# Prompt-attention value product moved from bank 6 to a spare column range of bank 5, with prompt scores issued one step earlier

A Trainium2 kernel in raw Bass, reviewed for correctness before it was run.

## The reference

~~~python
import math
import jax
import jax.numpy as jnp
from jax import lax
import numpy as np
D_MODEL = 1024
BATCH = 1
SEQ = 512
DEPTH = 1
DEC_BATCH = 8
DEC_SEQ = 4
PAST_LEN = 2048
PAGE_SIZE = 128
N_HEADS = 8
HEAD_DIM = 64
D_ATTN = N_HEADS * HEAD_DIM
MOBA_BLOCK = 256
MOBA_TOPK = 3
Q_BLOCK = 128
N_GROUPS = 8
D_SGU = 512
GROUP_DIM = D_SGU // N_GROUPS
CHUNK = 128
N_BUCKETS = 32
MAX_DISTANCE = 128
EPS = 1e-6
LN_EPS = 1e-5
SPLIT_POINTS = (D_ATTN, 2 * D_ATTN, 3 * D_ATTN, 4 * D_ATTN, 4 * D_ATTN + D_SGU, 4 * D_ATTN + 2 * D_SGU, 4 * D_ATTN + 3 * D_SGU, 4 * D_ATTN + 3 * D_SGU + D_MODEL)
D_IN_PROJ = 4 * D_ATTN + 3 * D_SGU + 2 * D_MODEL
kernel_name = 'hybrid_moba_gmlp_decode_step'
def rmsnorm(x, g):
    xf = x.astype(jnp.float32)
    y = xf * lax.rsqrt(jnp.mean(xf * xf, axis=-1, keepdims=True) + EPS)
    return (y * g.astype(jnp.float32)).astype(x.dtype)
def layernorm(x, g, b):
    xf = x.astype(jnp.float32)
    mu = jnp.mean(xf, axis=-1, keepdims=True)
    var = jnp.mean(jnp.square(xf - mu), axis=-1, keepdims=True)
    y = (xf - mu) * lax.rsqrt(var + LN_EPS)
    return (y * g.astype(jnp.float32) + b.astype(jnp.float32)).astype(x.dtype)
def rel_bucket(dist):
    max_exact = N_BUCKETS // 2
    d = jnp.maximum(dist, 0)
    df = jnp.maximum(d, 1).astype(jnp.float32)
    log_b = max_exact + (jnp.log(df / max_exact) / math.log(MAX_DISTANCE / max_exact) * (N_BUCKETS - max_exact)).astype(jnp.int32)
    return jnp.where(d < max_exact, d, jnp.minimum(log_b, N_BUCKETS - 1))
def mixer_inputs(x, norm_g, w_in, ln_g, ln_b):
    b, s = x.shape[0], x.shape[1]
    h = rmsnorm(x, norm_g)
    proj = jnp.einsum('bsd,de->bse', h, w_in)
    q, k, v, g_a, u, v_s, g_b, m_a, m_b = jnp.split(proj, SPLIT_POINTS, axis=-1)
    q = q.reshape(b, s, N_HEADS, HEAD_DIM)
    k = k.reshape(b, s, N_HEADS, HEAD_DIM)
    v = v.reshape(b, s, N_HEADS, HEAD_DIM)
    u = jax.nn.gelu(u)
    v_s = layernorm(jax.nn.gelu(v_s), ln_g, ln_b)
    return q, k, v, g_a, u, v_s, g_b, m_a, m_b
def merge_branches(x, attn, sgu, g_a, g_b, m_a, m_b, w_pa, w_pb, w_o):
    b, s = x.shape[0], x.shape[1]
    y_a = attn.reshape(b, s, D_ATTN) * jax.nn.silu(g_a)
    y_b = sgu * jax.nn.silu(g_b)
    mixed = jax.nn.sigmoid(m_a) * jnp.einsum('bse,ed->bsd', y_a, w_pa) + jax.nn.sigmoid(m_b) * jnp.einsum('bse,ed->bsd', y_b, w_pb)
    return x + jnp.einsum('bsd,de->bse', mixed, w_o)
def moba_prompt(q, k, v, rel_table):
    b, s = q.shape[0], q.shape[1]
    n_blk = -(-s // MOBA_BLOCK)
    n_qb = s // Q_BLOCK
    pad = n_blk * MOBA_BLOCK - s
    kb = jnp.pad(k, ((0, 0), (0, pad), (0, 0), (0, 0))).reshape(b, n_blk, MOBA_BLOCK, N_HEADS, HEAD_DIM).transpose(0, 3, 1, 2, 4)
    vb = jnp.pad(v, ((0, 0), (0, pad), (0, 0), (0, 0))).reshape(b, n_blk, MOBA_BLOCK, N_HEADS, HEAD_DIM).transpose(0, 3, 1, 2, 4)
    k_mean = jnp.mean(kb.astype(jnp.float32), axis=3)
    q_pos = jnp.arange(s)
    q_blk = q_pos // MOBA_BLOCK
    gate = jnp.einsum('bshd,bhnd->bhsn', q.astype(jnp.float32), k_mean)
    gate = jnp.where(jnp.arange(n_blk)[None, :] < q_blk[:, None], gate, -jnp.inf)
    n_sel = min(MOBA_TOPK, n_blk)
    _, sel = lax.top_k(gate, n_sel)
    valid = sel < q_blk[None, None, :, None]
    def to_items(a):
        return a.reshape(b, N_HEADS, n_qb, Q_BLOCK, n_sel).transpose(0, 2, 1, 3, 4).reshape(b * n_qb, N_HEADS, Q_BLOCK, n_sel)
    q_items = q.reshape(b * n_qb, Q_BLOCK, N_HEADS, HEAD_DIM)
    b_idx = jnp.repeat(jnp.arange(b), n_qb)
    qb_idx = jnp.tile(jnp.arange(n_qb), b)
    table_t = rel_table.T.astype(jnp.float32)
    offs = jnp.arange(MOBA_BLOCK)
    h_ar = jnp.arange(N_HEADS)[:, None, None]
    scale = HEAD_DIM ** -0.5
    n_k_sel = n_sel * MOBA_BLOCK
    def step(args):
        q_i, sel_i, valid_i, bi, qbi = args
        kb_i = kb[bi]
        vb_i = vb[bi]
        pos_i = qbi * Q_BLOCK + jnp.arange(Q_BLOCK)
        own = (qbi * Q_BLOCK) // MOBA_BLOCK
        k_sel = kb_i[h_ar, sel_i].astype(jnp.float32)
        v_sel = vb_i[h_ar, sel_i].astype(jnp.float32)
        k_own = lax.dynamic_index_in_dim(kb_i, own, axis=1, keepdims=False).astype(jnp.float32)
        v_own = lax.dynamic_index_in_dim(vb_i, own, axis=1, keepdims=False).astype(jnp.float32)
        qf = q_i.astype(jnp.float32) * scale
        sel_pos = sel_i[..., None] * MOBA_BLOCK + offs
        own_pos = own * MOBA_BLOCK + offs
        s_sel = jnp.einsum('qhd,hqnkd->hqnk', qf, k_sel) + table_t[h_ar[..., None], rel_bucket(pos_i[None, :, None, None] - sel_pos)]
        s_sel = jnp.where(valid_i[..., None], s_sel, -jnp.inf).reshape(N_HEADS, Q_BLOCK, n_k_sel)
        s_own = jnp.einsum('qhd,hkd->hqk', qf, k_own) + table_t[:, rel_bucket(pos_i[:, None] - own_pos[None, :])]
        s_own = jnp.where(own_pos[None, None, :] <= pos_i[None, :, None], s_own, -jnp.inf)
        p = jax.nn.softmax(jnp.concatenate([s_sel, s_own], axis=-1), axis=-1)
        out = jnp.einsum('hqk,hqkd->qhd', p[..., :n_k_sel], v_sel.reshape(N_HEADS, Q_BLOCK, n_k_sel, HEAD_DIM)) + jnp.einsum('hqk,hkd->qhd', p[..., n_k_sel:], v_own)
        return out.astype(q.dtype)
    out = lax.map(step, (q_items, to_items(sel), to_items(valid), b_idx, qb_idx))
    return out.reshape(b, s, N_HEADS, HEAD_DIM)
def moba_sample(q, k, v, cache_k, cache_v, layer, page_table, rel_table):
    db, t = q.shape[0], q.shape[1]
    n_pages = page_table.shape[1]
    past = n_pages * PAGE_SIZE
    ppb = MOBA_BLOCK // PAGE_SIZE
    own = past // MOBA_BLOCK
    n_full = own
    r = past - own * MOBA_BLOCK
    q_pos = past + jnp.arange(t)
    table_t = rel_table.T.astype(jnp.float32)
    scale = HEAD_DIM ** -0.5
    qf = q.astype(jnp.float32) * scale
    offs = jnp.arange(MOBA_BLOCK)
    logit_parts = []
    k_loc, v_loc = k, v
    if r > 0:
        own_pages = page_table[:, own * ppb:]
        k_loc = jnp.concatenate([cache_k[layer, own_pages].reshape(db, r, N_HEADS, HEAD_DIM).astype(k.dtype), k], axis=1)
        v_loc = jnp.concatenate([cache_v[layer, own_pages].reshape(db, r, N_HEADS, HEAD_DIM).astype(v.dtype), v], axis=1)
    loc_pos = own * MOBA_BLOCK + jnp.arange(r + t)
    s_loc = jnp.einsum('bthd,bkhd->bhtk', qf, k_loc.astype(jnp.float32)) + table_t[:, rel_bucket(q_pos[:, None] - loc_pos[None, :])][None]
    s_loc = jnp.where(loc_pos[None, None, None, :] <= q_pos[None, None, :, None], s_loc, -jnp.inf)
    if n_full > 0:
        k_full = cache_k[layer, page_table[:, :n_full * ppb]]
        k_mean = jnp.mean(k_full.astype(jnp.float32).reshape(db, n_full, ppb * PAGE_SIZE, N_HEADS, HEAD_DIM), axis=2)
        gate = jnp.einsum('bthd,bnhd->bhtn', q.astype(jnp.float32), k_mean)
        n_sel = min(MOBA_TOPK, n_full)
        _, sel = lax.top_k(gate, n_sel)
        page_idx = sel[..., None] * ppb + jnp.arange(ppb)
        phys = page_table[jnp.arange(db)[:, None, None, None, None], page_idx]
        h6 = jnp.arange(N_HEADS)[None, :, None, None, None, None]
        rows = jnp.arange(PAGE_SIZE)
        n_k_sel = n_sel * MOBA_BLOCK
        k_sel = cache_k[layer, phys[..., None], rows, h6].reshape(db, N_HEADS, t, n_k_sel, HEAD_DIM).astype(jnp.float32)
        v_sel = cache_v[layer, phys[..., None], rows, h6].reshape(db, N_HEADS, t, n_k_sel, HEAD_DIM).astype(jnp.float32)
        sel_pos = (sel[..., None] * MOBA_BLOCK + offs).reshape(db, N_HEADS, t, n_k_sel)
        h4 = jnp.arange(N_HEADS)[None, :, None, None]
        s_sel = jnp.einsum('bthd,bhtkd->bhtk', qf, k_sel) + table_t[h4, rel_bucket(q_pos[None, None, :, None] - sel_pos)]
        p = jax.nn.softmax(jnp.concatenate([s_sel, s_loc], axis=-1), axis=-1)
        out = jnp.einsum('bhtk,bhtkd->bthd', p[..., :n_k_sel], v_sel) + jnp.einsum('bhtk,bkhd->bthd', p[..., n_k_sel:], v_loc.astype(jnp.float32))
    else:
        p = jax.nn.softmax(s_loc, axis=-1)
        out = jnp.einsum('bhtk,bkhd->bthd', p, v_loc.astype(jnp.float32))
    return out.astype(q.dtype)
def sgu_prompt(u, v_n, w_s, b_s):
    b, s = u.shape[0], u.shape[1]
    nc = s // CHUNK
    vg = v_n.reshape(b, nc, CHUNK, N_GROUPS, GROUP_DIM)
    w = jnp.tril(w_s)
    z = jnp.einsum('gts,bcsgd->bctgd', w, vg) + b_s.T[None, None, :, :, None]
    return u * z.reshape(b, s, D_SGU)
def sgu_sample(u, v_n, w_s, b_s):
    b, t = u.shape[0], u.shape[1]
    vg = v_n.reshape(b, t, N_GROUPS, GROUP_DIM)
    w = jnp.tril(w_s[:, :t, :t])
    z = jnp.einsum('gts,bsgd->btgd', w, vg) + b_s[:, :t].T[None, :, :, None]
    return u * z.reshape(b, t, D_SGU)
def setup_inputs(seed: int = 0) -> dict:
    key = jax.random.key(seed)
    ks = jax.random.split(key, 18)
    n_pages = PAST_LEN // PAGE_SIZE
    n_used = DEC_BATCH * n_pages
    n_phys = (5 * n_used) // 4
    nrm = jax.random.normal
    f32 = jnp.float32
    x_prompt = nrm(ks[0], (BATCH, SEQ, D_MODEL), f32)
    x_sample = nrm(ks[1], (DEC_BATCH, DEC_SEQ, D_MODEL), f32)
    cache_k = nrm(ks[2], (DEPTH, n_phys, PAGE_SIZE, N_HEADS, HEAD_DIM), f32)
    cache_v = nrm(ks[3], (DEPTH, n_phys, PAGE_SIZE, N_HEADS, HEAD_DIM), f32)
    page_table = jax.random.permutation(ks[4], n_phys)[:n_used].reshape(DEC_BATCH, n_pages).astype(jnp.int32)
    rel_bias = 0.5 * nrm(ks[5], (N_BUCKETS, N_HEADS), f32)
    norm_g = 1.0 + 0.1 * nrm(ks[6], (DEPTH, D_MODEL), f32)
    w_in = nrm(ks[7], (DEPTH, D_MODEL, D_IN_PROJ), f32) * D_MODEL ** -0.5
    sgu_ln_g = 1.0 + 0.1 * nrm(ks[8], (DEPTH, D_SGU), f32)
    sgu_ln_b = 0.02 * nrm(ks[9], (DEPTH, D_SGU), f32)
    w_s = nrm(ks[10], (DEPTH, N_GROUPS, CHUNK, CHUNK), f32) * CHUNK ** -0.5
    b_s = 1.0 + 0.1 * nrm(ks[11], (DEPTH, N_GROUPS, CHUNK), f32)
    w_pa = nrm(ks[12], (DEPTH, D_ATTN, D_MODEL), f32) * D_ATTN ** -0.5
    w_pb = nrm(ks[13], (DEPTH, D_SGU, D_MODEL), f32) * D_SGU ** -0.5
    w_o = nrm(ks[14], (DEPTH, D_MODEL, D_MODEL), f32) * D_MODEL ** -0.5
    final_norm_g = 1.0 + 0.1 * nrm(ks[15], (D_MODEL,), f32)
    return {'x_prompt': x_prompt, 'x_sample': x_sample, 'cache_k': cache_k, 'cache_v': cache_v,
            'page_table': page_table, 'rel_bias': rel_bias, 'norm_g': norm_g, 'w_in': w_in,
            'sgu_ln_g': sgu_ln_g, 'sgu_ln_b': sgu_ln_b, 'w_s': w_s, 'b_s': b_s,
            'w_pa': w_pa, 'w_pb': w_pb, 'w_o': w_o, 'final_norm_g': final_norm_g}
def reference(x_prompt, x_sample, cache_k, cache_v, page_table, rel_bias, norm_g, w_in, sgu_ln_g, sgu_ln_b, w_s, b_s, w_pa, w_pb, w_o, final_norm_g):
    xp, xs = x_prompt, x_sample
    k_p_rows, v_p_rows, k_s_rows, v_s_rows, sgu_rows = [], [], [], [], []
    for l in range(DEPTH):
        q, k, v, g_a, u, v_n, g_b, m_a, m_b = mixer_inputs(xp, norm_g[l], w_in[l], sgu_ln_g[l], sgu_ln_b[l])
        attn = moba_prompt(q, k, v, rel_bias)
        sgu = sgu_prompt(u, v_n, w_s[l], b_s[l])
        xp = merge_branches(xp, attn, sgu, g_a, g_b, m_a, m_b, w_pa[l], w_pb[l], w_o[l])
        k_p_rows.append(k)
        v_p_rows.append(v)
        q, k, v, g_a, u, v_n, g_b, m_a, m_b = mixer_inputs(xs, norm_g[l], w_in[l], sgu_ln_g[l], sgu_ln_b[l])
        attn = moba_sample(q, k, v, cache_k, cache_v, l, page_table, rel_bias)
        sgu = sgu_sample(u, v_n, w_s[l], b_s[l])
        xs = merge_branches(xs, attn, sgu, g_a, g_b, m_a, m_b, w_pa[l], w_pb[l], w_o[l])
        k_s_rows.append(k)
        v_s_rows.append(v)
        sgu_rows.append(v_n)
    y_prompt = rmsnorm(xp, final_norm_g)
    y_sample = rmsnorm(xs, final_norm_g)
    k_prompt_new = jnp.stack(k_p_rows)
    v_prompt_new = jnp.stack(v_p_rows)
    k_sample_new = jnp.stack(k_s_rows)
    v_sample_new = jnp.stack(v_s_rows)
    sgu_v_sample_new = jnp.stack(sgu_rows)
    return (y_prompt, y_sample, k_prompt_new, v_prompt_new, k_sample_new, v_sample_new, sgu_v_sample_new)
_drawn_inputs = setup_inputs
def setup_inputs(seed=0):
    import zlib
    import numpy as np
    out = dict(_drawn_inputs(seed))
    spreads = {}
    factors = {'cache_k': 3.185, 'cache_v': 2.94, 'sgu_ln_b': 2.893, 'b_s': 2.74}
    for name, (base, spread) in spreads.items():
        noise = np.random.default_rng([zlib.crc32(name.encode()), seed]).standard_normal(out[name].shape)
        drawn = base * np.exp(spread * noise) if base else spread * noise
        out[name] = jnp.asarray(drawn.astype(out[name].dtype))
    for name, factor in factors.items():
        out[name] = (out[name] * factor).astype(out[name].dtype)
    return out
~~~

## The kernel before

This version passed the check below.

Parts that the change does not touch are left out, as marked.

~~~python
import math
from contextlib import ExitStack
import numpy as np
import concourse.bass as bass
from concourse import mybir
F32 = mybir.dt.float32
F32R = mybir.dt.float32r
I32 = mybir.dt.int32
ALU = mybir.AluOpType
ACT = mybir.ActivationFunctionType
AX = mybir.AxisListType
P = 128
DM = 1024
SEQ = 512
NB = 8
TD = 4
NSR = NB * TD
ROWS = SEQ + NSR
HALF = ROWS // 2
KC = DM // P
NH = 8
HD = 64
DA = NH * HD
PAIRS = DA // P
PAST = 2048
PG = 128
NPG = PAST // PG
PAGES = NB * NPG
TOPK = 3
NBUCK = 32
MAXD = 128
EPS = 1e-6
LN_EPS = 1e-5
UNIT = 8.0
NEG = -1e30
GELU_C = math.sqrt(2.0 / math.pi)
GELU_S = math.sqrt(0.044715)
VLEN = 384
KR = 5
VR_ = 4
KB = 6
N_QKV = 12
T_GA, T_GMA, T_GV, T_GU, T_GB, T_GMB, T_PB, T_PA, T_WO = 12, 16, 24, 28, 32, 36, 44, 48, 52
COLUMN = (list(range(0, 12)) + list(range(12, 16)) + list(range(28, 36)) + list(range(20, 24))
          + list(range(16, 20)) + list(range(24, 28)) + list(range(36, 44)))
N_TILES = 60
GA, GB, GMA, GU, GV, GMB = 0, 4, 8, 16, 20, 16
PIECES = [(2 * i, 2 * i + 1) for i in range(6)] + [(12,), (13,), (14,), (15,)]
MIXED = [0, 2, 1, 3, 4, 6, 5, 7]
LAG = 20
CLOSE = {28: 132, 29: 133, 30: 134, 31: 137}
EXTRA = 116
STEPS = 144
# ... lines 54 to 65 left out
C_ID, C_SUM, C_OWN, C_PAIR, C_TRI, C_FLIP = 0, 128, 256, 260, 262, 326
C_KEPT = 326
C_COLS = 454
I_E15, I_ELOC, I_EVEC, I_VMASK, I_LOCM = 0, 512, 640, 1024, 1408
I_COLS = 1664
T_TRIL, T_REP, T_DIAG = 0, 128, 160
T_COLS = 192
# ... lines 73 to 112 left out
def build(nc, x_p, x_s, cache_k, cache_v, page_table, rel_bias, norm_g, w_in, ln_g, ln_b, w_s, b_s, w_pa, w_pb,
          w_o, fin_g, cst, ini, sgc, y_p, y_s, k_p, v_p, k_s, v_s, sgu_s):
    with ExitStack() as ctx:
# ... lines 116 to 123 left out
        def sem(name):
            return ctx.enter_context(nc.semaphore(name))
        x_at = top[0]
        XH = sb("XH", [P, KC, ROWS], F32R)
        XL = sb("XL", [P, KC, ROWS], F32R)
        WRAW = sb("WRAW", [P, 2, KC, 2 * P])
        WH = sb("WH", [P, 2, KC, P], F32R)
        WL = sb("WL", [P, 2, KC, P], F32R)
        kv_at = top[0]
        KRAW = sb("KRAW", [P, KR, DA])
        KT = sb("KT", [P, KB, PAIRS, P])
        v_at = top[0]
        VRAW = sb("VRAW", [P, VR_, DA])
        qk_at = top[0]
        QT = sb("QT", [P, PAIRS, ROWS])
        KTS = sb("KTS", [P, PAIRS, ROWS])
        VROW = sb("VROW", [P, 4, DA])
        TPH = sb("TPH", [P, NH, 2 * P])
        APX = sb("APX", [P, 2, SEQ])
        APT = sb("APT", [P, 2, SEQ])
        g_at = top[0]
        G = sb("G", [P, 24, ROWS])
        TG = sb("TG", [P, 2, ROWS])
        CST = sb("CST", [P, C_KEPT])
        PTB = sb("PTB", [1, PAGES], I32)
        QC = sb("QC", [P, NB, PAIRS, 32])
        LOCS = sb("LOCS", [32, NB, 32])
        B15 = at("B15", [P, P], F32, top[0] - 4 * NB * 32)[96:128, :]
        VS = sb("VS", [P, DA])
        SC = sb("SC", [P, 4 * P])
        PT = sb("PT", [P, 4, P])
        SCL = sb("SCL", [32, 32])
        PLT = sb("PLT", [P, 32])
        OTS = sb("OTS", [P, P])
        ATS = sb("ATS", [P, PAIRS, NSR])
        KP = sb("KP", [P, 2, 4])
        R = sb("R", [P, 24])
        GS = sb("GS", [P, 24])
        CM1 = sb("CM1", [P, 8, 8])
        CM2 = sb("CM2", [P, 8, 8])
        RANK = sb("RANK", [P, 8])
        SEL = sb("SEL", [P, 8])
        BMX = sb("BMX", [P, 16])
        M1 = sb("M1", [P, 1])
        NEGM = sb("NEGM", [P, 1])
        OWN = sb("OWN", [P, 4, 2])
        OWS = sb("OWS", [P, 4])
        EB = sb("EB", [P, 4])
        L2 = sb("L2", [P, 5])
        LT = sb("LT", [P, 1])
        RL = sb("RL", [P, 1])
        LMX0 = sb("LMX0", [P, NB])
        LMX = sb("LMX", [P, NB])
        SS = sb("SS", [P, 16])
        MS = sb("MS", [P, 16])
        RSTD = sb("RSTD", [P, 8])
        NHALF = sb("NHALF", [P, 1])
        NMX = sb("NMX", [P, 2])
        PLS = sb("PLS", [P, 2])
        assert top[0] <= nc.sbuf_usable_end, (top[0], nc.sbuf_usable_end)
        o = g_at
        XR = at("XR", [P, 5, DM], F32, o); o += 5 * DM * 4
        GBC = at("GBC", [P, DM], F32, o); o += DM * 4
        JUNK = at("JUNK", [P, DM], F32, o); o += DM * 4
        INI = at("INI", [NBUCK, I_COLS], F32, o); o += I_COLS * 4
        TAB = at("TAB", [NBUCK, NH], F32, o); o += NH * 4
        TB = at("TB", [NBUCK, TD, P], F32, o); o += TD * P * 4
        VEC = at("VEC", [NH, VLEN], F32, o); o += VLEN * 4
        TREV = at("TREV", [P, NH, 2 * P], F32, o); o += NH * 2 * P * 4
        FLIP = at("FLIP", [P, P], F32, o); o += P * 4
        assert o <= g_at + 24 * ROWS * 4
        RS = at("RS", [P, 4, 4, P], F32, g_at + GB * ROWS * 4)
        VT = at("VT", [P, 2, ROWS], F32, g_at + GMA * ROWS * 4)
        RSS = at("RSS", [NSR, 4, P], F32, g_at + (GMA + 2) * ROWS * 4)
        o = qk_at
        YBH = at("YBH", [P, PAIRS, ROWS], F32R, o); o += PAIRS * ROWS * 4
        YBL = at("YBL", [P, PAIRS, ROWS], F32R, o); o += PAIRS * ROWS * 4
        mh_at = o
        VEX = at("VEX", [P, 8, DA], F32, o)
        VN = at("VN", [P, 4, DA], F32, o); o += 4 * DA * 4
        VNS = at("VNS", [NSR, DA], F32, o); o += DA * 4
        WSR = at("WSR", [P, NH, P], F32, o); o += NH * P * 4
        TZ = at("TZ", [P, 2, PAIRS, P], F32, o - NH * P * 4)
        WST = at("WST", [P, NH, P], F32, o); o += NH * P * 4
        WSB = at("WSB", [NSR, NH, NSR], F32, o); o += NH * NSR * 4
        LNG = at("LNG", [P, DA], F32, mh_at - PAIRS * ROWS * 4)
        LNB = at("LNB", [P, DA], F32, mh_at - PAIRS * ROWS * 4 + DA * 4)
        BSB = at("BSB", [P, PAIRS, P], F32, o)
        SGC = at("SGC", [P, T_COLS], F32, o); o += PAIRS * P * 4
        BST = at("BST", [P, 2, 8], F32, o); o += 64
        assert o <= g_at, (o, g_at)
        MH = at("MH", [P, KC, ROWS], F32R, mh_at)
        ML = at("ML", [P, KC, ROWS], F32R, kv_at)
        assert kv_at + 4 * KC * ROWS <= v_at
        FX = [at(f"FX{r}", [P, DM], F32, (x_at + 8704 + 4096 * r) if r < 2 else (x_at + 17408 + 8704 + 4096 * (r - 2)) if r < 4 else v_at)
              for r in range(5)]
        FG = at("FG", [P, DM], F32, v_at + 4096)
        FJ = at("FJ", [P, DM], F32, g_at + GB * ROWS * 4)
        FT = 16
        BK = [ctx.enter_context(nc.psum_tensor(f"BK{i}", [P, 512], F32)) for i in range(8)]
        SCB, OUT = BK[4], BK[5]
        MB = [BK[0], BK[1], BK[6], BK[7]]
        IDN = CST[:, C_ID:C_ID + P]
        SUM = CST[:, C_SUM:C_SUM + P]
        TRI = CST[:, C_TRI:C_TRI + 64].rearrange("p (n m) -> p n m", n=8)
        vec_d = nc.dram_tensor("vec_scratch", [NH, VLEN], F32, kind="Internal").ap()
        x_ld = [sem(f"x_ld{r}") for r in range(5)]
        cst_ld, ini_ld, pt_ld, gbc_ld = sem("cst_ld"), sem("ini_ld"), sem("pt_ld"), sem("gbc_ld")
        w_ld = [sem("w_ld0"), sem("w_ld1")]
        k_ld = [sem(f"k_ld{i}") for i in range(KR)]
        v_ld = [sem(f"v_ld{i}") for i in range(VR_ + 8)]
        zero_ok, ss_ok, ms_ok, rstd_ok, xn_ok = sem("zero_ok"), sem("ss_ok"), sem("ms_ok"), sem("rstd_ok"), sem("xn_ok")
        xt_pe, xt_hi, xt_lo = sem("xt_pe"), sem("xt_hi"), sem("xt_lo")
        tb_ok, tab_pe, tab_ok, vec_st, trev_ld = sem("tb_ok"), sem("tab_pe"), sem("tab_ok"), sem("vec_st"), sem("trev_ld")
        flip_ld, flip_pe, tph_ok = sem("flip_ld"), sem("flip_pe"), sem("tph_ok")
        w_hi, w_lo, pj = sem("w_hi"), sem("w_lo"), sem("pj")
        pj_ev = [sem("pj_ev0"), sem("pj_ev1")]
# ... lines 241 to 258 left out
        dchain = sem("dchain")
        def wait(eng, s, v):
            if v > 0:
                eng.wait_ge(s, v)
# ... lines 263 to 272 left out
        def _(sp):
            def load_w(m):
                wait(sp, w_lo, 2 * m - 2)
                slot = m % 2
                if 2 * m >= T_WO:
# ... lines 278 to 305 left out
            def load_k(i):
                if i % 4 == 0:
                    sp.load(k_regs, PTB[0:1, i:i + 4])
                wait(sp, kt_pe, i - KR + 1)
                page = sp.snap(k_regs[i % 4], min_val=0, max_val=cache_k.shape[1] - 1)
                sp.dma_start(KRAW[:, i % KR, :], cache_k[0, bass.ds(page, 1)].rearrange("a p h d -> (a p) (h d)")).then_inc(k_ld[i % KR], 16)
# ... lines 312 to 329 left out
            for t in range(STEPS):
# ... lines 331 to 350 left out
                if t == 84:
                    sp.wait_ge(av_ev, 16)
                    sp.dma_start(WSR[:], w_s[0].rearrange("g t s -> t g s")).then_inc(sgw_ld, 16)
                    sp.dma_start(SGC[:], sgc).then_inc(sgw_ld, 16)
                    sp.dma_start(LNG[:], bass.AP(ln_g.tensor, ln_g.offset, [[0, P], [1, DA]])).then_inc(ln_ld, 16)
                    sp.dma_start(LNB[:], bass.AP(ln_b.tensor, ln_b.offset, [[0, P], [1, DA]])).then_inc(ln_ld, 16)
                if t == 92:
                    sp.wait_ge(wsb_ok, 1)
                    for e in range(2):
                        sp.dma_start(BSB[e * HD:(e + 1) * HD], bass.AP(b_s.tensor, b_s.offset + e * P, [[0, HD], [2 * P, PAIRS], [1, P]])).then_inc(bs_ld, 16)
            for m in range(26, N_TILES // 2):
                load_w(m)
# ... lines 363 to 376 left out
        def _(pe):
            mm = pe.matmul
            def half(n, h, XA=XH, XB=XL):
                if h == 0:
                    pe.wait_ge(w_lo, n + 1)
                wait(pe, pj_ev[h], evictions_before(n))
                cols = slice(h * HALF, (h + 1) * HALF)
                for i in range(KC):
# ... lines 385 to 418 left out
            def turn_x(u):
                r, kk = u // 2, u % 2
                n = P if r < 4 else NSR
                wait(pe, xn_ok, r + 1)
                wait(pe, xt_lo, u - 3)
                for j in range(4):
                    k = 4 * kk + j
                    last = pe.transpose(BK[4 + u % 4][:, j * n:(j + 1) * n], XR[0:n, r, k * P:(k + 1) * P], IDN[0:n, 0:n])
                last.then_inc(xt_pe, 1)
            def rows(n):
                i = n - 4
                pe.wait_ge(pj_ev[0], n + 1)
                pe.wait_ge(pj_ev[1], n + 1)
                wait(pe, rs_ev, i - 1)
                bp, bs = BK[4 + 2 * (i % 2)], BK[5 + 2 * (i % 2)]
                src = KTS[:, n - 4] if n < 8 else VT[:, n % 2]
# ... lines 435 to 437 left out
            def flip(x):
                if x == 0:
                    pe.wait_ge(trev_ld, 16)
                    pe.wait_ge(flip_ld, 16)
                    pe.wait_ge(tab_ok, 1)
                wait(pe, tph_ok, x - 1)
                mm(BK[2 + x % 2][:], FLIP[:], TREV[:, 2 * x:2 * x + 2, :], start=True, stop=True).then_inc(flip_pe, 1)
            for u in range(6):
                turn_x(u)
            pe.wait_ge(xt_lo, 6)
            for n in range(N_QKV):
# ... lines 449 to 456 left out
                if n == 1:
# ... lines 458 to 460 left out
                    for t in range(TD):
                        mm(BK[3][0:32, 0:32], TB[:, t, 0:32], INI[:, I_ELOC + t * 32:I_ELOC + (t + 1) * 32], start=(t == 0), stop=(t == 3))
                    mm(BK[3][0:NH, 64:64 + VLEN], TAB[:], INI[:, I_EVEC:I_EVEC + VLEN], start=True, stop=True).then_inc(tab_pe, 1)
                if n - 1 >= 4:
                    rows(n - 1)
# ... lines 466 to 475 left out
                if n == 10:
                    pe.wait_ge(loc_ok, 1)
                    mm(BK[2][:, 0:NB], SUM, LMX0[:], start=True, stop=True).then_inc(lmx_pe, 1)
                run(half(n, 1))
            rows(N_QKV - 1)
            pe.wait_ge(lmx_ok, 1)
            def turn_page(i):
                pe.wait_ge(k_ld[i % KR], 16 * (i // KR + 1))
                if i % 2 == 0:
                    wait(pe, kt_act, i // 2)
                    if i >= 18 and i % 16 == 2:
                        pe.wait_ge(gm_ev, i // 16)
# ... lines 488 to 491 left out
                else:
                    wait(pe, kt_dve, i // 2)
                    if i >= 21 and i % 16 == 5:
                        pe.wait_ge(lm_ev, i // 16)
# ... lines 496 to 498 left out
            def page_scores(q):
# ... lines 500 to 502 left out
                if x == 0:
                    wait(pe, ex_ok, b)
                for c in range(PAIRS):
                    for j in range(4):
# ... lines 507 to 509 left out
            def page_values(v):
# ... lines 511 to 514 left out
                if p == 0:
                    pe.wait_ge(pt_ev, b + 1)
                    wait(pe, ots_ok, b)
                j, x = p % 4, p // 4
                for c in range(PAIRS):
# ... lines 520 to 527 left out
            def other_bank(t):
                if t % 2 == 1:
                    pe.wait_ge(kt_act, min(t // 2 + 1, 64))
                else:
                    pe.wait_ge(kt_dve, min(t // 2, 64))
                return BK[2 + (t + 1) % 2]
            def gate_sums(b, t):
                bk = other_bank(t)
                pe.wait_ge(r_ok, b + 1)
                mm(bk[:, 0:24], SUM, R[:], start=True, stop=True).then_inc(gm_pe, 1)
            def turn_probs(b, t):
                bk = other_bank(t)
                pe.wait_ge(ex_ok, b + 1)
                for x in range(4):
                    last = pe.transpose(bk[:, x * P:(x + 1) * P], SC[:, x * P:(x + 1) * P], IDN)
                last.then_inc(pt_pe, 1)
            def turn_local(b, t):
                bk = other_bank(t)
                pe.transpose(bk[0:32, 64:96], SCL[:], IDN[0:32, 0:32])
                mm(bk[:, 0:5], SUM, L2[:], start=True, stop=True, skip_group_check=True).then_inc(lm_pe, 1)
            def turn_out(b, t):
                bk = other_bank(t)
                pe.wait_ge(ots_ok, b + 1)
                pe.wait_ge(pt_ev, min(b + 2, NB))
                pe.transpose(bk[:, 0:P], OTS[:], IDN).then_inc(ot_pe, 1)
            def prompt_scores(i):
                c, y = i // 4, i % 4
                if i == 0:
                    pe.wait_ge(lmx_ok, 1)
                wait(pe, av_ev, i)
                n = (y + 1) * P
                for k0 in range(0, n, 256):
                    k1 = min(k0 + 256, n)
                    for e in range(2):
                        hd = slice(e * HD, (e + 1) * HD)
                        last = mm(BK[6 + e][:, k0:k1], QT[hd, c, y * P:(y + 1) * P], KTS[hd, c, k0:k1], start=True, stop=True)
                last.then_inc(ps_pe, 1)
            def prompt_turn(i):
                pe.wait_ge(ap_ok, 2 * i + 2)
                for e in range(2):
                    for j in range(i % 4 + 1):
                        last = pe.transpose(BK[6 + e][:, j * P:(j + 1) * P], APX[:, e, j * P:(j + 1) * P], IDN)
                last.then_inc(at_pe, 1)
            def prompt_values(i):
                c, y = i // 4, i % 4
                pe.wait_ge(a0_ok, i + 1)
                pe.wait_ge(a1_ok, i + 1)
                for j in range(y + 1):
                    for e in range(2):
                        hd = slice(e * HD, (e + 1) * HD)
                        last = mm(BK[6][hd, 0:P], VROW[:, j, c * P + e * HD:c * P + (e + 1) * HD], APT[:, e, j * P:(j + 1) * P],
                                  start=(j == 0), stop=(j == y))
                last.then_inc(av_pe, 1)
            def turn_mixing():
                pe.wait_ge(sgw_ld, 32)
                for g in range(NH):
                    last = pe.transpose(BK[6 + g // 4][:, g % 4 * P:(g % 4 + 1) * P], WSR[:, g, :], IDN)
                last.then_inc(wst_pe, 1)
            def sample_mixing():
                pe.wait_ge(wst_ok, 1)
                rep = SGC[:, T_REP:T_REP + 32]
                wst = WST[:]
                mm(BK[6][0:32, 0:256], rep, bass.AP(wst.tensor, wst.offset, [list(wst.ap[0]), [P, NH], [0, NB], [1, TD]]),
                   start=True, stop=True).then_inc(wsb_pe, 1)
            def turn_gated(r):
                n = P if r < 4 else NSR
                pe.wait_ge(ge_dve, 8)
# ... lines 595 to 601 left out
            def spatial(r):
                pe.wait_ge(vn_ok, r + 1)
                pe.wait_ge(vr_ev, min(r + 4, 5))
                wait(pe, z_ev, r - 1)
                bk = BK[6 + (r + 1) % 2]
                for g in range(NH):
# ... lines 608 to 624 left out
                            yield from branch(n, x, h, 4 * (n - T_PB) + 2 * x + h, YBH, YBL)
                for u in range(16):
                    n, x, h = unit_of(u)
                    if u < 2:
                        pe.wait_ge(yal_ok, u + 1)
                    yield from branch(n, x, h, 16 + u, XH, XL)
            fill = filling()
            for t in range(STEPS):
                if t < PAGES:
                    turn_page(t)
                run(fill, 2)
                if t % 4 == 0 and 4 <= t <= PAGES:
                    page_scores(t // 4 - 1)
                for q in range(NPG * NB // 4):
                    if t == values_step(q):
                        for v in range(4 * q, 4 * q + 4):
                            page_values(v)
                if t % 16 == 1 and t > 16 and t < 144:
                    gate_sums(t // 16 - 1, t)
                if t % 16 == 3 and t > 16 and t < 144:
                    turn_probs(t // 16 - 1, t)
                if t % 16 == 4 and t > 16 and t < 144:
                    turn_local(t // 16 - 1, t)
                if t % 16 == 5 and t > 32:
                    turn_out(t // 16 - 2, t)
                if t == 139:
                    turn_out(NB - 1, t)
                if t % 4 == 0 and 20 <= t < 84:
                    prompt_turn(t // 4 - 5)
                if t % 4 == 1 and 21 <= t < 85:
                    prompt_values(t // 4 - 5)
                if t % 4 == 2 and 18 <= t < 82:
                    prompt_scores(t // 4 - 4)
                if t == 87:
                    turn_mixing()
                if t == 89:
                    sample_mixing()
                if t in (90, 92, 94, 96, 98):
                    turn_gated((t - 90) // 2)
                if t in (100, 102, 104, 106, 108):
                    spatial((t - 100) // 2)
                run(fill, 2)
            run(fill, 999)
            def out_rows(u):
                kk, r = u // 5, u % 5
                n = P if r < 4 else NSR
                wait(pe, h_ok, u - 3)
                for j in range(4):
                    last = pe.transpose(BK[4 + u % 4][0:n, j * P:(j + 1) * P], G[:, FT + 4 * kk + j, r * P:r * P + n], IDN)
# ... lines 674 to 694 left out
        def _(act):
            def copy(o, i):
                return act.activation(o, i, ACT.Copy)
            def split_hi(n):
                m = n // 2
                act.wait_ge(w_ld[m % 2], w_need(m))
                wait(act, pj, matmuls_before(n - 1) if n > 1 else 0)
                copy(WH[:, n % 2], WRAW[:, m % 2, :, n % 2 * P:(n % 2 + 1) * P]).then_inc(w_hi, 1)
            def squares(r):
                n = P if r < 4 else NSR
                act.wait_ge(x_ld[r], 16)
                wait(act, ss_ok, r)
                act.activation(JUNK[0:n], XR[0:n, r, :], ACT.Square, accum_out=SS[0:n, r:r + 1]).then_inc(ss_ok, 1)
            def x_hi(r):
# ... lines 709 to 740 left out
            def page_out(i):
                act.wait_ge(kt_pe, i + 1)
                wait(act, sc_pe, (i - KB) // 4 + 1)
                copy(KT[:, i % KB], BK[2][:].rearrange("p (c n) -> p c n", c=PAIRS)).then_inc(kt_act, 1)
            def evict(n, h):
# ... lines 746 to 768 left out
            def gelu_square(g):
# ... lines 770 to 772 left out
                act.wait_ge(pj_ev[1], n + 1)
                wait(act, ge_dve, 2 * g - 2)
                act.activation(TG[:, g % 2], src, ACT.Square, scale=GELU_S).then_inc(ge_act, 1)
            def gelu_tanh(g):
                act.wait_ge(ge_dve, 2 * g + 1)
                act.activation(TG[:, g % 2], TG[:, g % 2], ACT.Tanh, scale=GELU_C).then_inc(ge_act, 1)
            def exponentials(b):
                act.wait_ge(eb_ok, b + 1)
                wait(act, lm_pe, b)
                wait(act, pt_pe, b)
                for x in range(4):
                    act.activation(SC[:, x * P:(x + 1) * P], SCB[:, x * P:(x + 1) * P], ACT.Exp, bias=EB[:, x:x + 1], scale=1.0 / UNIT,
# ... lines 785 to 789 left out
            def prompt_exp(i):
                n = (i % 4 + 1) * P
                act.wait_ge(pm_ok, i + 1)
                wait(act, at_pe, i)
                for e in range(2):
                    act.activation(APX[:, e, 0:n], BK[6 + e][:, 0:n], ACT.Exp, bias=NMX[:, e:e + 1], scale=1.0 / UNIT,
                                   accum_out=PLS[:, e:e + 1]).then_inc(ae_ok, 1)
            def prompt_out(i):
                n = (i % 4 + 1) * P
                act.wait_ge(at_pe, i + 1)
                wait(act, av_pe, i)
                copy(APT[:, 0, 0:n], BK[6][:, 0:n]).then_inc(a0_ok, 1)
            def mix_high(m):
                n, x, h = unit_of(PIECES[m][0])
# ... lines 804 to 849 left out
            def squares_of(r, kk, done):
                n = P if r < 4 else NSR
                act.wait_ge(h_ok, 5 * kk + r + 1)
                wait(act, done, r)
                half = slice(512 * kk, 512 * kk + 512)
                act.activation(FJ[0:n, half], FX[r][0:n, half], ACT.Square, accum_out=SS[0:n, 8 * kk + r:8 * kk + r + 1]).then_inc(done, 1)
# ... lines 856 to 868 left out
        def _(dve):
# ... lines 870 to 887 left out
            def mean_square(r):
                n = P if r < 4 else NSR
                dve.wait_ge(ss_ok, r + 1)
                dve.tensor_scalar(MS[0:n, r:r + 1], SS[0:n, r:r + 1], 1.0 / DM, EPS, ALU.mult, ALU.add).then_inc(ms_ok, 1)
            def normalise(r):
                n = P if r < 4 else NSR
# ... lines 894 to 896 left out
                dve.scalar_tensor_tensor(out=XR[0:n, r, :], in0=XR[0:n, r, :], scalar=RSTD[0:n, r:r + 1], in1=GBC[0:n], op0=ALU.mult,
                                         op1=ALU.mult).then_inc(xn_ok, 1)
            def x_lo(r):
                n = P if r < 4 else NSR
# ... lines 901 to 960 left out
            def page_out(i):
                dve.wait_ge(kt_pe, i + 1)
                wait(dve, sc_pe, (i - KB) // 4 + 1)
                dve.tensor_copy(KT[:, i % KB], BK[3][:].rearrange("p (c n) -> p c n", c=PAIRS)).then_inc(kt_dve, 1)
            def silu(n, h):
# ... lines 966 to 971 left out
                dve.scalar_tensor_tensor(out=G[:, g, cols], in0=TG[:, n % 2, cols], scalar=1.0, in1=BK[h][:, 0:HALF], op0=ALU.add,
                                         op1=ALU.mult).then_inc(pj_ev[h], 1)
            def gelu_inner(g):
                src = G[:, (GV if g < 4 else GU) + g % 4]
                dve.wait_ge(ge_act, 2 * g + 1)
                dve.scalar_tensor_tensor(out=TG[:, g % 2], in0=TG[:, g % 2], scalar=1.0, in1=src, op0=ALU.add, op1=ALU.mult).then_inc(ge_dve, 1)
            def gelu_outer(g):
                src = G[:, (GV if g < 4 else GU) + g % 4]
                dve.wait_ge(ge_act, 2 * g + 2)
                dve.scalar_tensor_tensor(out=src, in0=TG[:, g % 2], scalar=1.0, in1=src, op0=ALU.add, op1=ALU.mult).then_inc(ge_dve, 1)
            def gate_product(c):
                dve.wait_ge(pj_ev[0], T_GB + c + 1)
                dve.wait_ge(pj_ev[1], T_GB + c + 1)
                dve.wait_ge(ge_dve, 2 * (4 + c) + 2)
                dve.tensor_tensor(G[:, GB + c], G[:, GB + c], G[:, GU + c], ALU.mult).then_inc(ug_ok, 1)
            def block_sums(b):
                dve.wait_ge(sc_pe, 4 * b + 4)
# ... lines 989 to 996 left out
                dve.tensor_tensor(R[:, 8:24].rearrange("p (x j) -> p x j", x=4), bass.AP(own.tensor, own.offset, [list(own.ap[0]), [0, 4], [1, 4]]),
                                  bass.AP(kp.tensor, kp.offset + 4, [list(kp.ap[0]), [1, 4], [0, 4]]), ALU.mult).then_inc(r_ok, 1)
            def choose(b):
                dve.wait_ge(gm_pe, b + 1)
# ... lines 1001 to 1011 left out
                dve.tensor_tensor(OWN[:], sel.rearrange("p (x j) -> p x j", x=4), bass.AP(pair.tensor, pair.offset, [list(pair.ap[0]), [0, 4], [1, 2]]), ALU.mult)
                link(dve.tensor_tensor(BMX[:].rearrange("p (n j) -> p n j", n=8), GS[:, 8:24].rearrange("p (n j) -> p n j", n=8),
                                       bass.AP(sel.tensor, sel.offset, [list(sel.ap[0]), [1, 8], [0, 2]]), ALU.add))
                dve.tensor_reduce(OWS[:], OWN[:], AX.X, ALU.add)
                link(dve.tensor_reduce(M1[:], BMX[:], AX.X, ALU.max))
                link(dve.tensor_scalar(NEGM[:], M1[:], LMX[:, b:b + 1], -1.0 / UNIT, ALU.max, ALU.mult))
                dve.tensor_scalar(EB[:], OWS[:], NEGM[:], None, ALU.add).then_inc(eb_ok, 1)
            def local_out(b):
                dve.wait_ge(lm_pe, b + 1)
                dve.tensor_copy(PLT[0:32, :], BK[3][0:32, 64:96])
                dve.tensor_reduce(LT[:], BK[3][:, 0:5], AX.X, ALU.add).then_inc(lm_ev, 1)
                dve.wait_ge(lm_ev, b + 1)
                link(dve.reciprocal(RL[:], LT[:]))
            def scale_out(b):
                dve.wait_ge(lv_pe, b + 1)
                dve.tensor_scalar(OTS[:], OUT[:, 0:P], RL[:], None, ALU.mult).then_inc(ots_ok, 1)
            def sample_out(b):
                dve.wait_ge(ot_pe, b + 1)
                src = BK[2][:, 0:P]
                for e in range(2):
                    rr = slice(e * HD, (e + 1) * HD)
                    s = BK[2][rr, 4 * e:4 * e + 4]
                    last = dve.tensor_copy(ATS[rr, :, TD * b:TD * b + TD], bass.AP(s.tensor, s.offset, [list(s.ap[0]), [40, PAIRS], [1, TD]]))
                last.then_inc(ot_ev, 1)
            def prompt_max(i):
                c, n = i // 4, (i % 4 + 1) * P
                w = min(n, 2 * P)
                dve.wait_ge(ps_pe, i + 1)
                if i == 0:
                    dve.wait_ge(tph_ok, 4)
                for e in range(2):
# ... lines 1043 to 1047 left out
                link(top_of)
                dve.tensor_scalar(NMX[:], NMX[:], -1.0 / UNIT, None, ALU.mult).then_inc(pm_ok, 1)
            def prompt_norm(i):
                n = (i % 4 + 1) * P
                dve.wait_ge(ae_ok, 2 * i + 2)
                link(dve.reciprocal(PLS[:], PLS[:]))
                for e in range(2):
                    dve.tensor_scalar(APX[:, e, 0:n], APX[:, e, 0:n], PLS[:, e:e + 1], None, ALU.mult).then_inc(ap_ok, 1)
            def prompt_out(i):
                n = (i % 4 + 1) * P
                dve.wait_ge(at_pe, i + 1)
                wait(dve, av_pe, i)
                dve.tensor_copy(APT[:, 1, 0:n], BK[7][:, 0:n]).then_inc(a1_ok, 1)
            def prompt_gate(i):
                c, y = i // 4, i % 4
                dve.wait_ge(av_pe, i + 1)
                if y == 0:
                    dve.wait_ge(pj_ev[0], T_GA + c + 1)
                    dve.wait_ge(pj_ev[1], T_GA + c + 1)
                g = G[:, GA + c, y * P:(y + 1) * P]
                dve.tensor_tensor(g, BK[6][:, 0:P], g, ALU.mult).then_inc(av_ev, 1)
            def mask_mixing():
                dve.wait_ge(wst_pe, 1)
                tr = SGC[:, T_TRIL:T_TRIL + P]
                trb = bass.AP(tr.tensor, tr.offset, [list(tr.ap[0]), [0, 4], [1, P]])
                for x in range(2):
                    last = dve.tensor_tensor(WST[:, 4 * x:4 * x + 4, :], BK[6 + x][:].rearrange("p (g n) -> p g n", g=4), trb, ALU.mult)
                last.then_inc(wst_ok, 1)
            def mask_sample_mixing():
                dve.wait_ge(wsb_pe, 1)
                dg = SGC[0:32, T_DIAG:T_DIAG + 32]
                dve.tensor_tensor(WSB[:], BK[6][0:32, 0:256].rearrange("p (g n) -> p g n", g=NH),
                                  bass.AP(dg.tensor, dg.offset, [list(dg.ap[0]), [0, NH], [1, 32]]), ALU.mult).then_inc(wsb_ok, 1)
            def norm_rows(r):
                n = P if r < 4 else NSR
                bk = BK[6 + r % 2]
# ... lines 1084 to 1089 left out
                dve.tensor_scalar(MS[0:n, r:r + 1], BST[0:n, 1, 1:2], 4.0 * LN_EPS, None, ALU.add).then_inc(var_ok, 1)
                dve.scalar_tensor_tensor(out=dst, in0=bk[0:n, :], scalar=BST[0:n, 1, 0:1], in1=LNG[0:n], op0=ALU.subtract, op1=ALU.mult).then_inc(vr_ev, 1)
            def norm_scale(r):
                n = P if r < 4 else NSR
                dst = VN[:, r, :] if r < 4 else VNS[:]
                dve.wait_ge(vrs_ok, r + 1)
                dve.wait_ge(vr_ev, r + 1)
                dve.scalar_tensor_tensor(out=dst, in0=dst, scalar=RSTD[0:n, r:r + 1], in1=LNB[0:n], op0=ALU.mult, op1=ALU.add).then_inc(vn_ok, 1)
            def spatial(r):
                dve.wait_ge(z_pe, r + 1)
# ... lines 1100 to 1111 left out
                dve.wait_ge(z_ev, r + 1)
                dve.scalar_tensor_tensor(out=gb, in0=tz, scalar=0.5, in1=gb, op0=ALU.mult, op1=ALU.mult).then_inc(yb_ok, 1)
            def mixed_b(e):
                n, x, h = T_PB + e // 4, e % 4 // 2, e % 2
                dve.wait_ge(pj, matmuls_before(T_PB) + e + 1)
                g = G[:, GMB + mix_column(mix_tile(n), x), h * HALF:(h + 1) * HALF]
                dve.scalar_tensor_tensor(out=g, in0=g, scalar=1.0, in1=MB[e % 4][:, 0:HALF], op0=ALU.add, op1=ALU.mult).then_inc(mb_ev[e % 4], 1)
            def mixed_a(m):
                for e in PIECES[m]:
# ... lines 1121 to 1126 left out
                    g = G[:, GMA + j, h * HALF:(h + 1) * HALF]
                    dve.scalar_tensor_tensor(out=g, in0=g, scalar=1.0, in1=MB[e % 4][:, 0:HALF], op0=ALU.add, op1=ALU.mult).then_inc(mb_ev[e % 4], 1)
                for e in PIECES[m]:
                    dve.wait_ge(mb_ev[e % 4], 4 + e // 4 + 1)
# ... lines 1131 to 1140 left out
            for t in range(STEPS):
# ... lines 1142 to 1150 left out
                if t == 138:
                    scale_out(NB - 1)
                if t == 140:
                    sample_out(NB - 1)
                    dve.wait_ge(ot_ev, NB)
                    dve.tensor_tensor(G[:, GA:GA + 4, SEQ:ROWS], G[:, GA:GA + 4, SEQ:ROWS], ATS[:], ALU.mult).then_inc(ya_ok, 1)
                if t == 142:
                    dve.wait_ge(yah_ok, 2)
                    dve.tensor_tensor(XL[:, 0:4, SEQ:ROWS], G[:, GA:GA + 4, SEQ:ROWS], f32(XH[:, 0:4, SEQ:ROWS]), ALU.subtract).then_inc(yal_ok, 1)
                if t % 16 == 2 and t >= 34:
                    scale_out(t // 16 - 2)
                if t % 16 == 5 and t >= 20 and t < 144:
                    local_out(t // 16 - 1)
                if t % 2 == 1 and t < PAGES:
                    page_out(t)
                if t % 4 == 2 and 22 <= t < 86:
                    prompt_gate(t // 4 - 5)
                if t % 16 == 6 and t >= 38:
                    sample_out(t // 16 - 2)
                if t % 16 == 0 and t >= 16 and t < 144:
                    block_sums(t // 16 - 1)
                if t % 16 == 1 and t >= 16 and t < 144:
                    choose(t // 16 - 1)
                if t % 4 == 2 and 18 <= t < 82:
                    prompt_max(t // 4 - 4)
                if t % 4 == 3 and 19 <= t < 83:
                    prompt_norm(t // 4 - 4)
                if t % 4 == 0 and 20 <= t < 84:
                    prompt_out(t // 4 - 5)
                if t % 4 == 1 and 53 <= t < 85:
                    gelu_inner((t - 53) // 4)
                if t % 4 == 3 and 55 <= t < 87:
                    gelu_outer((t - 55) // 4)
                if t % 4 == 1 and 85 <= t < 101:
                    gate_product((t - 85) // 4)
                if t == 88:
                    mask_mixing()
                if t == 89:
                    mask_sample_mixing()
                if t in (91, 93, 95, 97, 99):
# ... lines 1191 to 1211 left out
            def residual(u):
# ... lines 1213 to 1217 left out
                hx = FX[r][0:n, 512 * kk:512 * kk + 512]
                dve.scalar_tensor_tensor(out=hx, in0=BK[4 + u % 4][0:n, :], scalar=0.25, in1=hx, op0=ALU.mult, op1=ALU.add).then_inc(h_ok, 1)
            for n in range(T_WO, N_TILES):
                if n + 1 < N_TILES:
# ... lines 1222 to 1225 left out
            for r in range(5):
                n = P if r < 4 else NSR
                dve.wait_ge(fsa_ok, r + 1)
                dve.tensor_scalar(MS[0:n, 8 + r:9 + r], SS[0:n, r:r + 1], 1.0 / DM, EPS, ALU.mult, ALU.add).then_inc(fma_ok, 1)
            def final_square(r):
                n = P if r < 4 else NSR
# ... lines 1232 to 1235 left out
            def final_scale(r):
# ... lines 1237 to 1240 left out
                dve.scalar_tensor_tensor(out=FX[r][0:n, :], in0=FX[r][0:n, :], scalar=RSTD[0:n, r:r + 1], in1=FG[0:n], op0=ALU.mult,
                                         op1=ALU.mult).then_inc(fy_ok, 1)
            residual(5)
            residual(6)
# ... lines 1245 to 1254 left out
        def _(pool):
            def f32(t):
                return t.bitcast(F32)
            def inverse_root(r, ready, done):
                n = P if r < 4 else NSR
                pool.wait_ge(ready, r + 1)
                wait(pool, done, r)
                pool.tensor_tensor(RSTD[0:n, r:r + 1], MS[0:n, r:r + 1], NHALF[0:n], ALU.pow).then_inc(done, 1)
            pool.wait_ge(zero_ok, 7)
# ... lines 1264 to 1288 left out
_INS = ["x_prompt", "x_sample", "cache_k", "cache_v", "page_table", "rel_bias", "norm_g", "w_in", "sgu_ln_g", "sgu_ln_b",
        "w_s", "b_s", "w_pa", "w_pb", "w_o", "final_norm_g"]
_OUTS = [(1, SEQ, DM), (NB, TD, DM), (1, 1, SEQ, NH, HD), (1, 1, SEQ, NH, HD), (1, NB, TD, NH, HD), (1, NB, TD, NH, HD), (1, NB, TD, DA)]
def kernel(**inputs):
# ... lines 1293 to 1298 left out
    for name, a in named:
        arrays[f"in_{name}"] = a
        args.append(nc.dram_tensor(f"in_{name}", a.shape, mybir.dt.from_np(a.dtype), kind="ExternalInput").ap())
    for i, shape in enumerate(_OUTS):
        args.append(nc.dram_tensor(f"out_{i}", shape, F32, kind="ExternalOutput").ap())
# ... lines 1304 to 1307 left out
~~~

## The change

The prompt attention pipeline used BK[6] for scores, transposed probabilities and the value product, so the next item's scores had to wait until the gate had read the product. The change puts the product in `HEADS`, columns 256 to 383 of BK[5], which the sample output `OUT` leaves unused. `prompt_scores` can then follow as soon as the probabilities have been copied out, one step earlier. New waits on `av_ev` and `av_pe` keep the tensor and vector engines from using BK[5] at the same time.

~~~diff
--- before.py
+++ after.py
@@ -221,8 +221,9 @@
         FJ = at("FJ", [P, DM], F32, g_at + GB * ROWS * 4)
         FT = 16
         BK = [ctx.enter_context(nc.psum_tensor(f"BK{i}", [P, 512], F32)) for i in range(8)]
         SCB, OUT = BK[4], BK[5]
+        HEADS = BK[5][:, 256:256 + P]
         MB = [BK[0], BK[1], BK[6], BK[7]]
         IDN = CST[:, C_ID:C_ID + P]
         SUM = CST[:, C_SUM:C_SUM + P]
         TRI = CST[:, C_TRI:C_TRI + 64].rearrange("p (n m) -> p n m", n=8)
@@ -553,9 +554,10 @@
             def prompt_scores(i):
                 c, y = i // 4, i % 4
                 if i == 0:
                     pe.wait_ge(lmx_ok, 1)
-                wait(pe, av_ev, i)
+                wait(pe, a0_ok, i)
+                wait(pe, a1_ok, i)
                 n = (y + 1) * P
                 for k0 in range(0, n, 256):
                     k1 = min(k0 + 256, n)
                     for e in range(2):
@@ -571,13 +573,14 @@
             def prompt_values(i):
                 c, y = i // 4, i % 4
                 pe.wait_ge(a0_ok, i + 1)
                 pe.wait_ge(a1_ok, i + 1)
+                wait(pe, av_ev, i)
                 for j in range(y + 1):
                     for e in range(2):
                         hd = slice(e * HD, (e + 1) * HD)
-                        last = mm(BK[6][hd, 0:P], VROW[:, j, c * P + e * HD:c * P + (e + 1) * HD], APT[:, e, j * P:(j + 1) * P],
-                                  start=(j == 0), stop=(j == y))
+                        last = mm(HEADS[hd, :], VROW[:, j, c * P + e * HD:c * P + (e + 1) * HD], APT[:, e, j * P:(j + 1) * P],
+                                  start=(j == 0), stop=(j == y), skip_group_check=True)
                 last.then_inc(av_pe, 1)
             def turn_mixing():
                 pe.wait_ge(sgw_ld, 32)
                 for g in range(NH):
@@ -636,8 +639,9 @@
                 if t % 4 == 0 and 4 <= t <= PAGES:
                     page_scores(t // 4 - 1)
                 for q in range(NPG * NB // 4):
                     if t == values_step(q):
+                        wait(pe, av_ev, min(t // 4 - 5, 16))
                         for v in range(4 * q, 4 * q + 4):
                             page_values(v)
                 if t % 16 == 1 and t > 16 and t < 144:
                     gate_sums(t // 16 - 1, t)
@@ -652,9 +656,9 @@
                 if t % 4 == 0 and 20 <= t < 84:
                     prompt_turn(t // 4 - 5)
                 if t % 4 == 1 and 21 <= t < 85:
                     prompt_values(t // 4 - 5)
-                if t % 4 == 2 and 18 <= t < 82:
+                if t % 4 == 1 and 17 <= t < 81:
                     prompt_scores(t // 4 - 4)
                 if t == 87:
                     turn_mixing()
                 if t == 89:
@@ -1023,8 +1027,9 @@
                 dve.wait_ge(lm_ev, b + 1)
                 link(dve.reciprocal(RL[:], LT[:]))
             def scale_out(b):
                 dve.wait_ge(lv_pe, b + 1)
+                dve.wait_ge(av_pe, min(4 * b + 4, 16))
                 dve.tensor_scalar(OTS[:], OUT[:, 0:P], RL[:], None, ALU.mult).then_inc(ots_ok, 1)
             def sample_out(b):
                 dve.wait_ge(ot_pe, b + 1)
                 src = BK[2][:, 0:P]
@@ -1064,9 +1069,9 @@
                 if y == 0:
                     dve.wait_ge(pj_ev[0], T_GA + c + 1)
                     dve.wait_ge(pj_ev[1], T_GA + c + 1)
                 g = G[:, GA + c, y * P:(y + 1) * P]
-                dve.tensor_tensor(g, BK[6][:, 0:P], g, ALU.mult).then_inc(av_ev, 1)
+                dve.tensor_tensor(g, HEADS, g, ALU.mult).then_inc(av_ev, 1)
             def mask_mixing():
                 dve.wait_ge(wst_pe, 1)
                 tr = SGC[:, T_TRIL:T_TRIL + P]
                 trb = bass.AP(tr.tensor, tr.offset, [list(tr.ap[0]), [0, 4], [1, P]])
@@ -1162,18 +1167,18 @@
                 if t % 16 == 5 and t >= 20 and t < 144:
                     local_out(t // 16 - 1)
                 if t % 2 == 1 and t < PAGES:
                     page_out(t)
+                if t % 4 == 2 and 18 <= t < 82:
+                    prompt_max(t // 4 - 4)
                 if t % 4 == 2 and 22 <= t < 86:
                     prompt_gate(t // 4 - 5)
                 if t % 16 == 6 and t >= 38:
                     sample_out(t // 16 - 2)
                 if t % 16 == 0 and t >= 16 and t < 144:
                     block_sums(t // 16 - 1)
                 if t % 16 == 1 and t >= 16 and t < 144:
                     choose(t // 16 - 1)
-                if t % 4 == 2 and 18 <= t < 82:
-                    prompt_max(t // 4 - 4)
                 if t % 4 == 3 and 19 <= t < 83:
                     prompt_norm(t // 4 - 4)
                 if t % 4 == 0 and 20 <= t < 84:
                     prompt_out(t // 4 - 5)
~~~

## The check

The check is the build for the chip, then a run in the instruction-level simulator with its race detector on. The run must end, and the outputs must be finite and agree with the reference within bounds. The ways it can end:

A. it passes
B. a data race: two accesses to the same memory (SBUF, PSUM or DRAM) that nothing orders, a PSUM bank conflict among them
C. a semaphore race: a wait that different increments can meet, or an increment or clear that is not ordered with a wait and can change what the wait sees
D. deadlock or hang: instructions wait on each other for ever, whether the build finds the cycle, the simulator stops, or the run times out
E. NaN or inf turns up in an output or on the way
F. wrong values: finite, but they differ from the reference by more than the check allows
G. a read of memory that was never written or still holds another tile's data, or an access out of bounds
H. the build refuses the kernel: no space, an operand or instruction that the hardware rules do not allow, or a check of the builder such as low-precision accumulation
I. the chip stops the program with an error

## The review, before the run

**BK[5], tensor engine against vector engine.** In the loop over `STEPS` the bank now has two readers on the vector engine, `prompt_gate` (`HEADS`) and `scale_out` (`OUT[:, 0:P]`).
- `prompt_gate(i)` runs at t = 22+4i after `av_pe`. The next writes to the bank are the page values at t = 24+4i. They wait for `av_ev` ≥ `min(t // 4 - 5, 16)` = i+1, which is gate i.
- `prompt_values(i+1)` waits for `av_ev` ≥ i+1.
- `scale_out(b)` at t = 16b+34 waits for `av_pe` ≥ 4b+4, which is `prompt_values(4b+3)` at t = 16b+33. The next write is page 0 of batch b+1, behind `wait(pe, ots_ok, b)`.

No bank conflict is left.

**BK[6] and BK[7].** `prompt_scores(i)` now waits for `a0_ok` and `a1_ok` ≥ i. These cover the last readers, the two `prompt_out` copies. Maxima, exponentials and transposes stay chained through `pm_ok`, `ae_ok`, `ap_ok` and `at_pe`. `turn_mixing` at t = 87 still comes after `av_ev` ≥ 16 through the load that feeds `sgw_ld`. Safe.

**Counts and deadlock.** Scores run at t = 17, 21, …, 77, sixteen times, and `prompt_max` at 18, …, 78. In step 17+4i the order on the tensor engine is values(i−1), then scores(i). `prompt_max(i)` before `prompt_gate(i-1)` on the vector engine needs nothing later. For batches 0 to 3 the new wait in `scale_out` names work that `prompt_gate` awaits later in the same step; for batches 4 to 7 it names work that `prompt_gate` already awaited. Each semaphore in the new waits has one incrementing engine and grows monotonically. No cycle was found.

**First use.** `prompt_scores(0)` at t = 17 follows `gate_sums(0)`, which waits for `r_ok` from the vector engine. The earlier start therefore exposes no setup access that the old step hid.

**Shapes.** `HEADS` is 128 columns inside one bank, the output partitions are unchanged, and the gate still has a single PSUM input. Its columns do not overlap `OUT`.

**Accumulation state of BK[5].** This place deserves the least trust. `OUT` gathers one batch over sixteen pages. `page_values` has its opening branch at `if p == 0`, and `scale_out` evacuates once per batch after `lv_pe`. Its matmul lines are not shown, but that structure implies start at page 0 and plain accumulation afterwards.

With `LAG = 20`, `CLOSE` and the new wait's `t // 4 - 5`, the quarters of batch 0 fall at t = 20, 24, 28 and 32. `prompt_values` runs at t = 21, 25, 29 and 33, so the first three land between them while the `OUT` group is open.

Each `prompt_values` issues `start=(j == 0)` on partitions 0–63 and 64–127, which together are all four quadrants. The Trainium skill's PSUM page states that a first matmul clears the written-bits of the whole 2 KiB bank in the quadrants it writes, not only the columns it addresses. Disjoint columns are therefore no protection.

Traced for batch 0:
- t = 20 stores pages 0–3.
- t = 21 clears their bits, so page 4 at t = 24 overwrites instead of adding.
- t = 25 and t = 29 do the same to the next two quarters.
- At t = 34 `scale_out` reads only pages 12–15 and the local part, still divided by the full softmax sum.

Batches 0 to 3 are hit, with quarters at t = 20 to 80 and prompt values at 21 to 81. Batches 4 to 7 come later and are clean. `HEADS` itself is right, because its whole group runs inside one call.

`skip_group_check=True` silences the check of overlapping groups and changes nothing in the bits. The semaphore waits do not help either, because both writers are on the tensor engine and their order is itself the problem.

**Size of the error.** The result stays finite. Up to twelve of sixteen pages of selected values are dropped, and `cache_v` is scaled by 2.94. The error reaches `y_sample` at order one for half the sequences, well past rounding.

The remaining doubt is whether a group check on the page matmuls objects first, or whether the hidden lines accumulate in another way.

Chances: A 4, B 3, C 1, D 2, E 1, F 84, G 1, H 3, I 1.
Forecast: F

## The result

The version gave wrong values.

~~~text
output 0 (1, 512, 1024): relative error 5.666e-07 (under 2e-2 is asked for); farthest at (0, 207, 568): -0.629037618637085 for -0.6290419101715088
output 1 (8, 4, 1024): relative error 2.050e-01 (under 2e-2 is asked for); farthest at (0, 3, 845): 2.1946873664855957 for 0.7737309336662292
output 2 (1, 1, 512, 8, 64): relative error 4.878e-07 (under 2e-2 is asked for); farthest at (0, 0, 0, 5, 44): 3.8612167835235596 for 3.8612117767333984
output 3 (1, 1, 512, 8, 64): relative error 4.891e-07 (under 2e-2 is asked for); farthest at (0, 0, 367, 0, 14): -2.7533669471740723 for -2.753361463546753
output 4 (1, 8, 4, 8, 64): relative error 4.864e-07 (under 2e-2 is asked for); farthest at (0, 2, 3, 0, 13): 3.103926181793213 for 3.1039223670959473
output 5 (1, 8, 4, 8, 64): relative error 4.873e-07 (under 2e-2 is asked for); farthest at (0, 7, 2, 4, 22): 2.1734869480133057 for 2.1734836101531982
output 6 (1, 8, 4, 512): relative error 5.528e-07 (under 2e-2 is asked for); farthest at (0, 3, 3, 484): 3.8802905082702637 for 3.8802950382232666
~~~

## Why

**The fault.** Two accumulation groups share one PSUM bank, and one of them restarts while the other is still open. These lines put the prompt value product into the bank that holds the sample output:

- `SCB, OUT = BK[4], BK[5]`
- `HEADS = BK[5][:, 256:256 + P]`
- `last = mm(HEADS[hd, :], ...)` with `start=(j == 0)`

The columns do not overlap. However, a matmul with `start` set clears the written-bits of the whole 2 KiB bank in every quadrant it writes. The two `hd` slices cover partitions 0–63 and 64–127, so one `prompt_values` call clears all four quadrants of BK[5].

**The order of events.** The tensor engine issues page values for `OUT` at steps given by `values_step`, whose body is left out. `LAG = 20`, `CLOSE[28] = 132` (which is 4·28+20) and the new wait's `t // 4 - 5` all fit a step of 20+4q for quarter q. `prompt_values(i)` runs at t = 21+4i.

For batch 0 this gives:

1. t = 20: pages 0–3 are accumulated into `OUT`.
2. t = 21: `prompt_values(0)` clears the bits of `OUT`; the data stay.
3. t = 24: the next page value, issued without `start`, finds clear bits and overwrites.
4. t = 25/28 and 29/32: the same happens twice more.

At t = 34 `scale_out(0)` copies a sum that lacks the first three quarters. It still multiplies by `RL`, the reciprocal of the full softmax sum. Quarters of batches 0–3 fall at t = 20…80 and prompt values at t = 21…81. Batch 4 begins at t = 84 and should be clean.

**The printed errors fit.** Only output 1, `y_sample`, fails, at 2.050e-01, and its farthest point lies in batch 0. Output 0 agrees to 5.666e-07, so the `HEADS` product, its gate and the new prompt schedule gave right values. Outputs 4, 5 and 6 clear the sample key and value projections and the normalised gating input.

**Lines that are not the cause.** The waits on `a0_ok`, `a1_ok`, `av_ev` and `av_pe`, the earlier `prompt_scores` and the exchange of `prompt_max` and `prompt_gate` order accesses. No order between whole calls helps while a prompt product lies between two quarters. The harmful order is the tensor engine's own program order, and the wait before `page_values` leaves it as it is. `skip_group_check=True` did not protect the older group.

**Repair.** None is shown. The one the evidence supports is to return the value product and the gate's read to `BK[6][:, 0:P]`, with `wait(pe, av_ev, i)` back in `prompt_scores`. The vector order must return too. Otherwise `prompt_max(i)` stands before `prompt_gate(i-1)` and waits for scores that wait for that gate. Undoing the whole change gives the earlier version, which passed.

A repair that keeps `HEADS` would use no `start` in `prompt_values` and have the vector engine zero `HEADS` before every item, after the previous gate's read and before the product, with waits that also keep the zeroing apart from the page matmuls that write BK[5]. This is not run.

**Not settled.** The `start` flags of the page matmuls and the place of the local product are left out. No error per batch is printed, so the limit to batches 0–3 is derived. It is also not shown whether the check would have stopped the kernel without `skip_group_check=True`.

## On a chip

Yes. The Trainium skill's PSUM page describes this case as measured on trn2: a second group's first matmul clears the first group's bits across the bank and quadrants, the partial sum is then overwritten, and no error is raised. That the kernel itself does this on a chip is not run.

## The review in hindsight

The forecast was right, and so was the cause. The deciding step was to set the 2 KiB clearing region against the disjoint columns of `OUT` and `HEADS`, and then to lay the quarters at t = 20, 24, 28, 32 against the prompt values at t = 21, 25, 29, 33. The statement that "`HEADS` itself is right" is borne out by output 0.

One claim went further than the code printed: that `scale_out` reads "pages 12–15 and the local part". Where the local product is issued is left out. `prompt_values(3)` at t = 33 clears the bits once more, so a local product issued after it would also overwrite pages 12–15. The letter does not depend on this.

## What to carry to other kernels

When a matmul output is moved into unused columns of a PSUM bank, look for an accumulation group in that bank that stays open across calls. A `start` clears the written-bits of the whole 2 KiB bank in the quadrants written, so disjoint columns and complete semaphore waits do not protect the older group. List the steps of both groups in issue order and see whether any `start` falls between another group's first and last matmul. Where one output alone is wrong, as here, look first at what shares a bank with the path that produces it.
